# Gated delta rule, forgetting attention, and product-key expert retrieval transformer layer

A Trainium2 kernel in raw Bass, and a series of changes to it. Each change is traced through the code, then its result is given.

The sequence of 1024 tokens is handled in two halves of 512. Each half runs projections, a chunked delta-rule recurrence over four chunks, softmax attention with decay, a gated mixing loop, a layer norm, and a product-key top-16 search. GpSimd then gathers the selected expert rows into `ringA` and `ringB`. VectorE forms the dot products, ScalarE the Gelu and the diagonal weights, and TensorE accumulates the weighted rows in banks 6 and 7; the first half's expert groups are interleaved with later work through `peer` calls under `if on:`. Every engine has its own program, and counting semaphores, many of them started at 1 by GpSimd, order the reuse of PSUM banks, ring slots and the shared `arena`.

## The inputs

The reference program's inputs, by name, type and shape:

~~~text
x: float32 [1, 1024, 1024]
w_in: float32 [1, 1024, 5648]
gdn_conv_w: float32 [1, 4, 1536]
gdn_a_log: float32 [1, 4]
gdn_dt_bias: float32 [1, 4]
gdn_norm_w: float32 [1, 128]
fox_f_bias: float32 [1, 8]
w_out_gdn: float32 [1, 512, 1024]
w_out_fox: float32 [1, 512, 1024]
w_o: float32 [1, 1024, 1024]
ln1_g: float32 [1, 1024]
ln1_b: float32 [1, 1024]
peer_wq: float32 [1, 1024, 2048]
peer_keys: float32 [1, 8, 2, 128, 128]
peer_u: float32 [1, 16384, 1024]
peer_v: float32 [1, 16384, 1024]
ln2_g: float32 [1, 1024]
ln2_b: float32 [1, 1024]
~~~

## The kernel

This version passes the check below. Parts that the changes do not touch are left out, as marked.

~~~python
import concourse.bass as bass
from concourse import mybir
from contextlib import ExitStack
F32 = mybir.dt.float32
U32 = mybir.dt.uint32
ALU = mybir.AluOpType
ACT = mybir.ActivationFunctionType
AX = mybir.AxisListType
D = 1024
SEQ = 1024
P = 128
KB = D // P
T = 512
HALVES = SEQ // T
TT = T // P
GH = 4
FH = 8
FD = 64
PH = 8
TOPK = 16
ALPHA = 2.0 ** 0.25
NEG = -3.0e38
ROWS = 96
BETA0, FOX0 = 32, 64
LEVELS = 6
UNIT = 2
UNITS = TOPK // UNIT
GROUPS = TT * PH
ARENA = 19000
I_QKV, I_Z, I_SM, I_FQK, I_FV, I_MIX, I_WO, I_PQ = 0, 12, 13, 14, 22, 23, 31, 33
ITEMS = 49
def build(nc, x, xT, w_qkv, w_z, w_sm, w_fqk, w_fv, w_mix, w_out, w_pq, conv_w, bias96, alog96,
          norm_w, ln, experts, out):
    ctx = ExitStack()
    with ctx:
        def sb(name, shape, dt=F32):
            return ctx.enter_context(nc.sbuf_tensor(name, shape, dt))
        def sem(name):
            return ctx.enter_context(nc.semaphore(name))
        def sems(name, n=2):
            return [sem(f"{name}{i}") for i in range(n)]
        def dram(name, *shape):
            return nc.dram_tensor(name, list(shape), F32, kind="Internal").ap()
        B = [ctx.enter_context(nc.psum_tensor(f"bank{i}", [P, 512], F32)) for i in range(8)]
        BY = B[6:8]
# ... lines 46 to 79 left out
            def __init__(self, at):
                self.at = at
            def take(self, *shape, rows=P):
                n = 1
                for s in shape:
                    n *= s
                v = arena[0:rows, self.at:self.at + n]
                self.at += n
                assert self.at <= ARENA, self.at
                if len(shape) == 2:
                    v = v.rearrange("p (a b) -> p a b", a=shape[0])
                if len(shape) == 3:
                    v = v.rearrange("p (a b c) -> p a b c", a=shape[0], b=shape[1])
                return v
# ... lines 94 to 115 left out
        MS = r.take(2, GH, P)
# ... lines 117 to 182 left out
        s_hc, s_yv, s_ys, s_y, s_out = sem("s_hc"), sem("s_yv"), sem("s_ys"), sem("s_y"), sem("s_out")
        block = ctx.enter_context(nc.Block())
        def item(n, w):
            return wslot[:, n % 2, 0:w * 128].rearrange("p (k c) -> p k c", k=w)
        def wide(n):
            return wslot[:, n % 2, :].rearrange("p (k c) -> p k c", k=KB)
        def flat(v):
            return v.rearrange("p a b -> p (a b)")
        def slots(hf, u):
            if hf == 0 or u < 4:
                return [ringA[:, UNIT * (u % 4) + k, :] for k in range(UNIT)]
            return [ringB[:, UNIT * (u - 4) + k, :] for k in range(UNIT)]
        def uses(hf, b, u):
            if hf == 0:
                return u % 4, 2 * b + u // 4
            return (u, b + 2 * GROUPS) if u < 4 else (u, b)
        @block.sync
        def _(sp):
            for dst, src, s in ((cw[:, :, :], conv_w, s_fst[0]), (bias_c[:, :], bias96, s_fst[1]),
                                (alog_c[:, :], alog96, s_out), (normB[:, :], norm_w.to_broadcast([P, P]), s_load)):
                sp.dma_start(dst, src).then_inc(s, 16)
            for k in range(2):
                sp.dma_start(ln2B[:, k, :], ln[2 + k:3 + k, :].to_broadcast([P, D])).then_inc(s_load, 16)
            def load(n, dst, src, i=0):
                if n >= 2:
                    sp.wait_ge(s_wdone, n - 1 + 2 * i)
                sp.dma_start(dst, src).then_inc(s_w[n % 2], 16)
            def load_pairs(first, w, src, at, count):
                with sp.Fori(0, count // 2) as i:
                    for j in range(2):
                        n = first + at + j
                        load(n, item(n, w), src[bass.ds(2 * i + (at + j), 1)].rearrange("a p k c -> p (a k) c"), i)
            for hf in range(HALVES):
# ... lines 216 to 237 left out
                sp.wait_ge(s_rowst, 16 * (hf + 1))
                sp.wait_ge(s_zst, 16 * (hf + 1))
                sp.wait_ge(s_fvst, 16 * (hf + 1))
                for j in range(2):
                    sp.wait_ge(s_fst[j], 16 + 160 * (hf + 1))
                sp.wait_ge(s_rTe, hf + 1)
                with sp.Fori(0, TT) as c:
                    sp.wait_ge(g["og"], 1 + c + TT * hf)
                    for dst, r0 in ((gB, 0), (bB, BETA0)):
                        for h in range(GH):
                            sp.dma_start(dst[:, h, :], d_rows[r0 + h:r0 + h + 1, bass.ds(c * P + hf * T, P)]
                                         .to_broadcast([P, P])).then_inc(s_gb, 16)
                    sp.dma_start(qkvt, d_qkv[:, :, bass.ds(c * P + hf * T, P)].rearrange("a p t -> p a t")
                                 ).then_inc(s_gb, 16)
                    sp.dma_start(zt, d_z[bass.ds(c * P + hf * T, P), :]).then_inc(s_gb, 16)
                sp.wait_ge(g["oT"], 1 + TT * (hf + 1))
                W = T * (hf + 1)
                with sp.Fori(0, FH // 2) as i:
                    for j in range(2):
                        sp.wait_ge(s_attd[j], 1 + i + 4 * hf)
                        sp.dma_start(qh[:, j, :], d_fqk[bass.ds(2 * i, 1), FD * j:FD * (j + 1), half]
                                     .rearrange("a p t -> p (a t)")).then_inc(s_att[j], 16)
                        sp.dma_start(kh[:, j, 0:W], d_fqk[bass.ds(2 * i + 1, 1), FD * j:FD * (j + 1), 0:W]
                                     .rearrange("a p t -> p (a t)")).then_inc(s_att[j], 16)
                        sp.dma_start(vh[:, j, 0:W // P, :], d_fv[0:W, bass.ds(i * P + FD * j, FD)]
                                     .rearrange("(k p) d -> p k d", p=P)).then_inc(s_att[j], 16)
                        sp.dma_start(cB[:, j, 0:W], d_rows[bass.ds(2 * i + (FOX0 + j), 1), 0:W]
                                     .to_broadcast([P, W])).then_inc(s_att[j], 16)
                for j in range(2):
                    sp.wait_ge(s_attd[j], 1 + 4 * (hf + 1))
                sp.dma_start(xTm, xT[:, half].rearrange("(k p) t -> p k t", p=P)).then_inc(s_xTm, 16)
# ... lines 269 to 271 left out
                sp.wait_ge(s_wdone, n0 + I_WO)
                for j in range(2):
                    sp.wait_ge(s_mix[j], 1 + 4 * (hf + 1))
                sp.dma_start(xn, x[half, :].rearrange("(t p) d -> p t d", p=P)).then_inc(s_xn, 16)
                for k in range(2):
                    sp.dma_start(ln1B[:, k, :], ln[k:k + 1, :].to_broadcast([P, D])).then_inc(s_xn, 16)
                for j in range(2):
                    load(n0 + I_PQ + j, item(n0 + I_PQ + j, 9), w_pq[j])
                sp.wait_ge(s_h1, TT * (hf + 1))
                sp.dma_start(d_h1[half, :].rearrange("(t p) d -> p t d", p=P), h1).then_inc(s_h1st, 16)
                load_pairs(n0 + I_PQ, 9, w_pq, 2, 14)
            sp.wait_ge(s_out, 16 + 16 * TT * HALVES)
        @block.gpsimd
        def _(pool):
            for s in (*s_fev, *s_raw, *s_conv, *s_silu, *s_attd, *s_sc, s_T, s_O, s_Te, s_Oe, *s_mix, *s_pqe,
                      *s_sce, *s_top, *s_pv, s_yadd, g["lp"], g["S"], g["og"], g["oT"], s_diag, s_wgt):
                pool.sem_inc(s, 1)
            pool.memset(ones[:, :], 1.0)
            pool.memset(ident[:, :], 0.0)
            pool.memset(state[:, :, :], 0.0)
            pool.memset(halo[:, :, :], 0.0)
            pool.memset(fcarry[:, :], 0.0)
            pool.memset(eps_l2[:, :], 1e-6)
            pool.memset(negup[:, :], 1e30)
            pool.iota(iota16[:, :], [[1, TOPK]], base=0, channel_multiplier=0, allow_small_or_imprecise_dtypes=True)
            pool.drain()
            pool.affine_select(out=ident[:, :], in_=ident[:, :], compare_op=ALU.not_equal, fill=1.0, base=0,
                               pattern=[[-1, P]], channel_multiplier=1)
            pool.affine_select(out=incl[:, :], in_=ones[:, :], compare_op=ALU.is_ge, fill=0.0, base=0,
                               pattern=[[1, P]], channel_multiplier=-1)
            pool.affine_select(out=strict[:, :], in_=ones[:, :], compare_op=ALU.is_gt, fill=0.0, base=0,
# ... lines 303 to 321 left out
            for hf in range(HALVES):
                def stage(b):
                    pool.tensor_copy(istage[:, :], eidx[:, hf, :, :, :].rearrange("p t h k -> p (t h) k")
                                     [:, bass.ds(b, 1), :].rearrange("p a k -> p (a k)")).then_inc(s_stage, 1)
                def gates(b):
                    pool.tensor_copy(gcur[:, :], gate[:, hf, :, :, :].rearrange("p t h k -> p (t h) k")
                                     [:, bass.ds(b, 1), :].rearrange("p a k -> p (a k)")).then_inc(s_stage, 1)
                def gather(b, u):
                    k = slice(UNIT * u, UNIT * (u + 1))
                    r, used = uses(hf, b, u)
                    pool.wait_ge(s_pv[r], used + 1)
                    pool.tensor_tensor(icur[:, k], istage[:, k], izero[:, :], ALU.add).then_inc(s_idx, 1)
                    pool.wait_ge(s_idx, 2 * UNITS * b + (2 * UNITS * GROUPS * hf + 2 * u + 1))
                    pool.tensor_tensor(ispare[:, :], izero[:, :], izero[:, :], ALU.add).then_inc(s_idx, 1)
                    for n, slot in enumerate(slots(hf, u)):
                        c = UNIT * u + n
                        pool.indirect_dma_start(
                            out=slot, out_offset=None, in_=experts,
                            in_offset=bass.IndirectOffsetOnAxis(ap=icur[:, c:c + 1], axis=0),
                        ).then_inc(s_gat[r], 16)
                def weigh(b, u):
                    k = slice(UNIT * u, UNIT * (u + 1))
                    pool.wait_ge(s_gel, UNITS * b + (UNITS * GROUPS * hf + u + 1))
                    pool.tensor_tensor(wgt[:, k], gel[:, k], gcur[:, k], ALU.mult).then_inc(s_wgt, 1)
                ahead = 4 if hf == 0 else UNITS
                pool.wait_ge(s_sel, PH * (hf + 1))
                if hf:
                    pool.wait_ge(s_h1st, 16 * (hf + 1))
                    pool.wait_ge(s_wdone, ITEMS * HALVES)
                pool.wait_ge(s_idx, 2 * UNITS * GROUPS * hf) if hf else None
                stage(0)
                pool.wait_ge(s_stage, 2 * GROUPS * hf + 1)
                for u in range(ahead):
                    gather(0, u)
                def group(b, more):
                    pool.wait_ge(s_wgt, UNITS * b + (UNITS * GROUPS * hf + 1))
                    gates(b)
                    for u in range(UNITS):
                        if u + ahead == UNITS and more:
                            pool.wait_ge(s_idx, 2 * UNITS * b + 2 * UNITS * (GROUPS * hf + 1))
                            stage(b + 1)
                            pool.wait_ge(s_stage, 2 * b + (2 * GROUPS * hf + 3))
                        elif u == 0:
                            pool.wait_ge(s_stage, 2 * b + (2 * GROUPS * hf + 2))
                        if u == 0:
                            weigh(b, 0)
                        if u + 1 < UNITS:
                            weigh(b, u + 1)
                        v = u + ahead
                        if v < UNITS:
                            gather(b, v)
                        elif more:
                            gather(b + 1, v - UNITS)
                with pool.Fori(0, GROUPS - 1) as b:
                    group(b, True)
                group(GROUPS - 1, False)
        @block.scalar
        def _(act):
            act.wait_ge(s_const, 1)
            act.wait_ge(s_load, 16 * 3)
            act.wait_ge(s_fst[0], 16)
            act.wait_ge(s_fst[1], 16)
            act.wait_ge(s_out, 16)
            act.activation(alog_c[:, :], alog_c[:, :], ACT.Exp).then_inc(s_cst2, 1)
            def peer(hf, b, u0, u1):
                for u in range(u0, u1):
                    k = slice(UNIT * u, UNIT * (u + 1))
                    n = UNITS * b + (UNITS * GROUPS * hf + u + 1)
                    act.wait_ge(s_dot, n)
                    act.activation(gel[:, k], dots[:, k], ACT.Gelu).then_inc(s_gel, 1)
                    act.wait_ge(s_wgt, n + 1)
                    if u >= 2:
                        r, used = uses(hf, b, u - 2)
                        act.wait_ge(s_pv[r], used + 2)
                    for c in range(UNIT * u, UNIT * (u + 1)):
                        last = act.activation(diag[:, c % (2 * UNIT), :], ident[:, :], ACT.Copy, scale=wgt[:, c:c + 1])
                    last.then_inc(s_diag, 1)
            def group_end(hf, b):
                for u in (UNITS - 2, UNITS - 1):
                    r, used = uses(hf, b, u)
                    act.wait_ge(s_pv[r], used + 2)
            def load_h(tile):
                act.dma_start(h_cur[:, :], d_h1[bass.ds(tile * P, P), :]).then_inc(s_hc, 16)
            def tile_end(tile, more=True):
                act.wait_ge(s_yv, tile + 1)
                act.activation(pmv[:, 1:2], pmv[:, 1:2], ACT.Sqrt).then_inc(s_ys, 1)
                act.wait_ge(s_y, tile + 1)
                act.dma_start(out[bass.ds(tile * P, P), :], Y[:, :]).then_inc(s_out, 16)
                if more:
                    load_h(tile + 1)
            def store_block(j, n_blk, dst):
                act.dma_start(dst, fst[:, j, :]).then_inc(s_fst[j], 16)
            for hf in range(HALVES):
# ... lines 415 to 455 left out
                with act.Fori(0, 2) as i:
                    for j in range(4):
# ... lines 458 to 460 left out
                        act.activation(fst[:, r, :], B[r][:, :], ACT.Copy,
                                       scale=(FD ** -0.5 if r == 0 else 1.0)).then_inc(s_fev[r], 1)
                        act.wait_ge(s_fev[r], 2 * i + (2 + j // 2 + 4 * hf))
                        act.dma_start(d_fqk[bass.ds(4 * i + j, 1), :, half].rearrange("a p t -> p (a t)"),
# ... lines 465 to 481 left out
                with act.Fori(0, TT) as c:
                    tau = c + (TT * hf + 1)
                    act.wait_ge(g["ssum"], tau)
                    for k in range(2):
                        act.activation(flat(nr[:, 4 * k:4 * k + 4, :]), B[k][:, :],
                                       ACT.Sqrt, bias=eps_l2[:, :]).then_inc(g["norm"], 1)
                    act.wait_ge(g["diff"], tau)
                    act.activation(egB, gB, ACT.Exp)
                    act.activation(DT, DT, ACT.Exp)
# ... lines 491 to 493 left out
                    if on:
                        peer(0, 8 + 2 * c, 0, 2)
                    act.wait_ge(g["prod"], tau)
                    for h in range(GH):
                        act.activation(kd[:, h, :], B[2][:, h * P:(h + 1) * P], ACT.Copy, scale=gd[:, h:h + 1])
                        last = act.activation(vb[:, h, :], B[3][:, h * P:(h + 1) * P], ACT.Copy,
                                              scale=colS[:, BETA0 + h:BETA0 + h + 1])
                    last.then_inc(g["scaled"], 1)
                    act.wait_ge(g["t0p"], tau)
                    act.activation(flat(Tm), B[1][:, :], ACT.Copy).then_inc(g["t0"], 1)
                    for l in range(LEVELS):
                        act.wait_ge(g["lp"], c * LEVELS + (TT * hf * LEVELS + l + 2))
                        act.activation(flat(Pm), B[4][:, :], ACT.Copy).then_inc(g["lpe"], 1)
                        if on:
                            peer(0, 8 + 2 * c, l + 2, l + 3)
                    if on:
                        group_end(0, 8 + 2 * c)
                    act.wait_ge(g["wu"], tau)
                    act.activation(flat(wT), B[1][:, :], ACT.Copy).then_inc(g["wte"], 1)
                    if on:
                        peer(0, 9 + 2 * c, 0, 3)
                    act.wait_ge(g["o"], tau)
                    act.activation(flat(o), B[4][:, :], ACT.Copy)
                    act.drain()
                    act.activation(osq, o, ACT.Square).then_inc(g["osq"], 1)
                    if on:
                        peer(0, 9 + 2 * c, 3, 6)
                    act.wait_ge(g["ss"], tau)
                    act.activation(rs4, ss, ACT.Sqrt).then_inc(g["rt"], 1)
                    act.wait_ge(g["ogt"], tau)
                    act.activation(oTg[:, :, bass.ds(c * P, P)],
                                   B[0][:, :].rearrange("p (a b) -> p a b", a=GH), ACT.Copy).then_inc(g["oT"], 1)
                    if on:
                        peer(0, 9 + 2 * c, 6, 8)
# ... lines 528 to 532 left out
                    def softmax(m):
                        nk = 4 * hf + m % 4 + 1
                        act.wait_ge(s_sc[m % 2], 4 * it + (m // 2 + 2))
                        act.activation(sx[:, m % 2, 0:nk * P], sx[:, m % 2, 0:nk * P], ACT.Exp,
                                       bias=nm[:, m % 2:m % 2 + 1],
                                       accum_out=rsum[:, m % 2:m % 2 + 1]).then_inc(s_ex[m % 2], 1)
# ... lines 539 to 551 left out
                    if on:
                        group_end(0, 16 + i)
                for tt in range(TT):
                    act.wait_ge(s_OT, 4 * hf + tt + 1)
                    act.activation(oTf[:, :, tt * P:(tt + 1) * P],
                                   B[4 + tt % 2][:, :].rearrange("p (a b) -> p a b", a=4), ACT.Copy).then_inc(s_OTe, 1)
                with act.Fori(0, 4) as i:
                    for j in range(2):
                        it = i + (4 * hf + 1)
                        act.wait_ge(s_ga[j], it)
                        act.wait_ge(s_mix[j], it)
                        act.activation(sg[:, j, 0, :], B[3 * j][:, :], ACT.Sigmoid).then_inc(s_sga[j], 1)
                        act.wait_ge(s_gb2[j], it)
                        act.activation(sg[:, j, 1, :], B[3 * j + 2][:, :], ACT.Sigmoid).then_inc(s_sg[j], 1)
                        if on:
                            peer(0, 20 + i, *((0, 2), (2, 8))[j])
                    if on:
                        group_end(0, 20 + i)
                if on:
                    tile_end(2)
                for tt in range(TT):
                    act.wait_ge(s_var, 4 * hf + tt + 1)
                    act.activation(mv[:, 1:2], mv[:, 1:2], ACT.Sqrt).then_inc(s_std, 1)
                for tt in range(TT):
                    act.wait_ge(s_hT, 4 * hf + tt + 1)
                    for k in range(2):
                        last = act.activation(h1T[:, 4 * k:4 * k + 4, tt * P:(tt + 1) * P],
                                              B[2 * (tt % 2) + k][:, :].rearrange("p (a b) -> p a b", a=4), ACT.Copy)
                    last.then_inc(s_hTe, 1)
                with act.Fori(0, PH) as i:
                    it = i + (PH * hf + 1)
# ... lines 583 to 585 left out
                    for j in range(2):
                        act.wait_ge(s_scr[j], it)
                        act.wait_ge(s_top[j], it)
                        act.activation(sc[:, j, :, :], B[2 + j][:, :].rearrange("p (a b) -> p a b", a=TT),
                                       ACT.Copy).then_inc(s_sce[j], 1)
                        if on:
                            peer(0, 24 + i, 2 * j, 2 * j + 2)
# ... lines 593 to 610 left out
        def _(dve):
# ... lines 612 to 619 left out
            def top16(vals, v16, i16):
                dve.max(v16[:, 0:8], vals)
                dve.drain()
                dve.max_index(i16[:, 0:8].bitcast(U32), v16[:, 0:8], vals)
                dve.drain()
                dve.match_replace(vals, v16[:, 0:8], vals, NEG)
                dve.drain()
                dve.max(v16[:, 8:16], vals)
                dve.drain()
                dve.max_index(i16[:, 8:16].bitcast(U32), v16[:, 8:16], vals)
# ... lines 630 to 644 left out
            def peer(hf, b, u0, u1):
                for u in range(u0, u1):
                    r, used = uses(hf, b, u)
                    dve.wait_ge(s_gat[r], 16 * UNIT * used + 16 * UNIT)
                    for n, slot in enumerate(slots(hf, u)):
                        c = UNIT * u + n
                        last = dve.tensor_tensor_reduce(
                            out=slot[:, 0:D], in0=slot[:, 0:D], in1=h_cur[:, :], scale=1.0, scalar=0.0,
                            op0=ALU.mult, op1=ALU.add, accum_out=dots[:, c:c + 1])
                    last.then_inc(s_dot, 1)
            def group_end(hf, b):
                dve.drain()
                r, used = uses(hf, b, UNITS - 1)
                dve.wait_ge(s_pv[r], used + 2)
                for k in range(2):
                    last = dve.tensor_tensor(Y[:, k * 512:(k + 1) * 512], Y[:, k * 512:(k + 1) * 512],
                                             BY[k][:, :], ALU.add)
                last.then_inc(s_yadd, 1)
            def tile_start(tile):
                dve.wait_ge(s_hc, 16 * tile + 16)
                dve.wait_ge(s_out, 16 * tile + 16)
                dve.tensor_scalar(Y[:, :], h_cur[:, :], ALPHA, None, ALU.mult)
            def tile_end(tile):
                dve.drain()
                layernorm(Y[:, :], ln2B, pst, pmv, s_yv, s_ys, tile + 1).then_inc(s_y, 1)
            for hf in range(HALVES):
# ... lines 671 to 699 left out
                V, A, E, U, L, XS = sm
# ... lines 701 to 757 left out
                with dve.Fori(0, TT) as c:
# ... lines 759 to 773 left out
                    dve.tensor_tensor(kbT, kn, bB, ALU.mult).then_inc(g["qk"], 1)
                    dve.wait_ge(g["exps"], tau)
                    dve.tensor_tensor(DT, DT, incl[:, None, :].to_broadcast([P, GH, P]), ALU.mult)
                    dve.tensor_tensor(qg, qn, egB, ALU.mult)
# ... lines 778 to 782 left out
                    dve.drain()
                    dve.wait_ge(g["prod"], tau)
                    dve.tensor_tensor(flat(MT), B[4][:, :], flat(DTs), ALU.mult)
                    dve.drain()
# ... lines 787 to 792 left out
                    dve.tensor_tensor(flat(QK), B[5][:, :], flat(DT), ALU.mult)
                    dve.wait_ge(g["scaled"], tau)
                    for h in range(GH):
                        last = dve.tensor_scalar(kbg[:, h, :], B[2][:, h * P:(h + 1) * P], be[:, h:h + 1], None, ALU.mult)
                    last.then_inc(g["kbg"], 1)
                    dve.drain()
                    dve.wait_ge(g["t0"], tau)
                    for l in range(LEVELS):
                        if l:
# ... lines 802 to 811 left out
                    if on:
                        group_end(0, 8 + 2 * c)
                    dve.wait_ge(g["wu"], tau)
                    dve.tensor_copy(flat(u), B[2][:, :])
                    dve.drain()
                    dve.wait_ge(g["ws"], tau)
                    dve.tensor_tensor(flat(vn), flat(u), B[3][:, :], ALU.subtract).then_inc(g["vn"], 1)
                    if on:
                        peer(0, 9 + 2 * c, 0, 3)
                    dve.wait_ge(g["o"], tau)
                    for h in range(GH):
                        last = dve.scalar_tensor_tensor(state[:, h, :], state[:, h, :], egB[:, h, P - 1:P],
                                                        B[5][:, h * P:(h + 1) * P], ALU.mult, ALU.add)
                    last.then_inc(g["S"], 1)
                    if on:
                        peer(0, 9 + 2 * c, 3, 6)
                    dve.wait_ge(g["osq"], tau)
                    dve.tensor_reduce(ss, osq, AX.X, ALU.add)
                    dve.drain()
                    dve.tensor_scalar(ss, ss, 1.0 / P, 1e-6, ALU.mult, ALU.add).then_inc(g["ss"], 1)
                    dve.wait_ge(g["rt"], tau)
                    dve.reciprocal(rs4, rs4)
                    dve.drain()
                    for h in range(GH):
                        dve.scalar_tensor_tensor(og[:, h, :], o[:, h, :], rs4[:, h:h + 1], normB[:, :], ALU.mult, ALU.mult)
                    dve.drain()
                    dve.tensor_tensor(flat(og), flat(og), zt, ALU.mult).then_inc(g["og"], 1)
                    if on:
                        peer(0, 9 + 2 * c, 6, 8)
                        group_end(0, 9 + 2 * c)
                if on:
                    tile_end(1)
                    tile_start(2)
                dve.wait_ge(g["oT"], 1 + TT * (hf + 1))
                with dve.Fori(0, FH // 2) as i:
                    it = i + 4 * hf
                    def scores(m):
                        j, qt, r = m // 4, m % 4, m % 2
                        nk = 4 * hf + qt + 1
                        if qt == 0:
                            dve.wait_ge(s_att[j], 64 * it + 64)
                            dve.tensor_tensor(cBd, cB[:, j, hf * T:(hf + 1) * T].rearrange("p (a b) -> p a b", a=TT),
                                              negup[:, None, :].to_broadcast([P, TT, P]), ALU.add)
                            dve.drain()
                        dve.wait_ge(s_S[r], 4 * it + (m // 2 + 1))
                        dve.wait_ge(s_T, 8 * it + max(m, 1))
                        n_full = (nk - 1) * P
                        for k0 in range(0, n_full, 512):
                            k1 = min(n_full, k0 + 512)
                            dve.tensor_tensor(sx[:, r, k0:k1], B[2 * r + k0 // 512][:, 0:k1 - k0], cB[:, j, k0:k1],
                                              ALU.subtract)
                        off = n_full % 512
                        dve.tensor_tensor(sx[:, r, n_full:n_full + P], B[2 * r + n_full // 512][:, off:off + P],
                                          cBd[:, qt, :], ALU.subtract)
                        dve.drain()
                        dve.tensor_reduce(nm[:, r:r + 1], sx[:, r, 0:nk * P], AX.X, ALU.max, negate=True).then_inc(s_sc[r], 1)
# ... lines 868 to 910 left out
                with dve.Fori(0, PH) as i:
                    for j in range(2):
                        dve.wait_ge(s_sce[j], i + (PH * hf + 2))
                        dve.memset(tv[:, j, :, :], NEG)
                        dve.drain()
                        for tt in range(TT):
                            top16(sc[:, j, tt, :], tv[:, j, tt, :], ti[:, j, tt, :])
                        dve.drain()
                        dve.tensor_copy(tf[:, j, :, :], ti[:, j, :, :].bitcast(U32)).then_inc(s_top[j], 1)
                        if on:
                            peer(0, 24 + i, 2 * j, 2 * j + 2)
# ... lines 922 to 974 left out
        def _(pe):
            pe.wait_ge(s_const, 1)
            def peer(hf, b, u0, u1):
                for u in range(u0, u1):
                    if u == 0:
                        pe.wait_ge(s_yadd, b + (GROUPS * hf + 1))
                    pe.wait_ge(s_diag, UNITS * b + (UNITS * GROUPS * hf + u + 2))
                    r, used = uses(hf, b, u)
                    for m, slot in enumerate(slots(hf, u)):
                        c = UNIT * u + m
                        for n in range(2):
                            last = pe.matmul(BY[n][:, :], diag[:, c % (2 * UNIT), :],
                                             slot[:, D + n * 512:D + (n + 1) * 512],
                                             start=(c == 0), stop=(c == TOPK - 1))
                    last.then_inc(s_pv[r], 1)
            def block_mm(bank, w, rhs, nk=KB, k0=0):
                for k in range(nk):
                    last = pe.matmul(bank[:, :], w[:, k0 + k, :], rhs[:, k, :], start=(k == 0), stop=(k == nk - 1))
                return last
            def natural(n, call, hf, lhs, between=None):
                pe.wait_ge(s_w[n % 2], 16 * (n // 2 + 1))
                w = wide(n)
                for tt in range(TT):
                    pe.wait_ge(s_natev[tt % 2], 8 * hf + 2 * call + tt // 2)
                    for k in range(KB):
                        last = pe.matmul(B[2 + tt % 2][:, :], lhs[:, k, tt * P:(tt + 1) * P], w[:, k, :],
                                         start=(k == 0), stop=(k == KB - 1))
                    last.then_inc(s_nat, 1)
                    if between:
                        between(tt)
                pe.drain().then_inc(s_wdone, 1)
            def transpose4(bank, src):
                for h in range(4):
                    last = pe.transpose(bank[:, h * P:(h + 1) * P], src[:, h, :], ident[:, :])
                return last
            def heads(bank, lhs, rhs):
                for h in range(GH):
                    last = pe.matmul(bank[:, h * P:(h + 1) * P], lhs[:, h, :], rhs[:, h, :], start=True, stop=True)
                return last
            for hf in range(HALVES):
# ... lines 1015 to 1051 left out
                        if on and j:
                            peer(0, 4 + i, 2 * j - 2, 2 * j)
                    if on:
                        peer(0, 4 + i, 6, 8)
                natural(n0 + I_FV, 1, hf, xTs, (lambda tt: peer(0, 6, 2 * tt - 2, 2 * tt) if tt else None) if on else None)
                for k in range(2):
                    pe.wait_ge(s_natev[k], 8 * hf + 4)
                    pe.wait_ge(s_fev[k], 1 + 4 * (hf + 1))
                if on:
                    peer(0, 6, 6, 8)
                    peer(0, 7, 0, 8)
                with pe.Fori(0, TT) as c:
                    tau = c + (TT * hf + 1)
                    lev = c * LEVELS
                    pe.wait_ge(g["sq"], tau)
                    pe.wait_ge(g["oT"], tau)
                    for k in range(2):
                        last = pe.matmul(B[k][:, :], ones[:, :], flat(sq[:, 4 * k:4 * k + 4, :]), start=True, stop=True)
                    last.then_inc(g["ssum"], 1)
                    pe.wait_ge(g["qk"], tau)
                    pe.wait_ge(g["exps"], tau)
                    transpose4(B[2], kn)
                    transpose4(B[3], vt)
                    heads(B[4], kn, kbT)
                    heads(B[5], kn, qn).then_inc(g["prod"], 1)
                    if on:
                        peer(0, 8 + 2 * c, 0, 2)
                    pe.wait_ge(g["x0"], tau)
                    transpose4(B[1], X).then_inc(g["t0p"], 1)
                    pe.wait_ge(g["t0"], tau)
                    for l in range(LEVELS):
                        pe.wait_ge(g["ms"], lev + (TT * hf * LEVELS + l + 1))
                        if l:
                            pe.wait_ge(g["lx"], lev + (TT * hf * LEVELS + l))
                        heads(B[4], MS[:, l % 2, :, :], Tm).then_inc(g["lp"], 1)
                        if on and l:
                            peer(0, 8 + 2 * c, l + 1, l + 2)
# ... lines 1089 to 1094 left out
                    pe.wait_ge(g["lx"], lev + (TT * hf * LEVELS + LEVELS))
                    pe.wait_ge(g["kbg"], tau)
                    heads(B[1], kbg, X)
                    heads(B[2], X, vb).then_inc(g["wu"], 1)
                    pe.wait_ge(g["wte"], tau)
                    pe.wait_ge(g["S"], c + (TT * hf + 1))
                    heads(B[3], wT, state).then_inc(g["ws"], 1)
                    pe.wait_ge(g["vn"], tau)
                    for h in range(GH):
                        s = slice(h * P, (h + 1) * P)
                        pe.matmul(B[4][:, s], qg[:, h, :], state[:, h, :], start=True, stop=False)
                        pe.matmul(B[4][:, s], QK[:, h, :], vn[:, h, :], start=False, stop=True)
                    heads(B[5], kd, vn).then_inc(g["o"], 1)
                    if on:
                        peer(0, 9 + 2 * c, 0, 6)
                    pe.wait_ge(g["og"], tau + 1)
                    transpose4(B[0], og).then_inc(g["ogt"], 1)
                    if on:
                        peer(0, 9 + 2 * c, 6, 8)
                pe.wait_ge(g["oT"], 1 + TT * (hf + 1))
                with pe.Fori(0, FH // 2) as i:
                    it = i + 4 * hf
                    def qk_scores(m):
                        j, qt, r = m // 4, m % 4, m % 2
                        nk = 4 * hf + qt + 1
                        if qt == 0:
                            pe.wait_ge(s_att[j], 64 * it + 64)
                        pe.wait_ge(s_sc[r], 4 * it + (m // 2 + 1))
                        for k0 in range(0, nk * P, 512):
                            k1 = min(nk * P, k0 + 512)
                            last = pe.matmul(B[2 * r + k0 // 512][:, 0:k1 - k0], qh[:, j, qt * P:(qt + 1) * P],
                                             kh[:, j, k0:k1], start=True, stop=True)
                        last.then_inc(s_S[r], 1)
                    qk_scores(0)
                    for m in range(8):
# ... lines 1130 to 1150 left out
                    if tt >= 2:
                        pe.wait_ge(s_OTe, 4 * hf + tt - 1)
                    transpose4(B[4 + tt % 2], Osb[:, tt, :].rearrange("p (a b) -> p a b", a=4)).then_inc(s_OT, 1)
                pe.wait_ge(s_OTe, 4 * (hf + 1))
                pe.wait_ge(s_xTm, 16 * (hf + 1))
                with pe.Fori(0, 4) as i:
                    for j in range(2):
                        n = n0 + I_MIX + j
                        it = i + (4 * hf + 1)
                        pe.wait_ge(s_w[n % 2], 16 * i + 16 * (n // 2 + 1))
                        pe.wait_ge(s_mix[j], it)
                        w = item(n, 24)
                        block_mm(B[3 * j], w, xTm).then_inc(s_ga[j], 1)
                        block_mm(B[3 * j + 1], w, oTg, nk=4, k0=16)
                        block_mm(B[3 * j + 2], w, xTm, k0=8).then_inc(s_gb2[j], 1)
                        if on and j:
                            peer(0, 20 + i, 0, 2)
                        pe.wait_ge(s_sga[j], it)
                        block_mm(B[3 * j], w, oTf, nk=4, k0=20).then_inc(s_wdone, 1)
                    if on:
                        peer(0, 20 + i, 2, 8)
                for j in range(2):
                    pe.wait_ge(s_mix[j], 1 + 4 * (hf + 1))
                for nh in range(2):
                    natural(n0 + I_WO + nh, 2 + nh, hf, mixT)
                for k in range(2):
                    pe.wait_ge(s_natev[k], 8 * (hf + 1))
                for tt in range(TT):
                    pe.wait_ge(s_h1, 4 * hf + tt + 1)
                    if tt >= 2:
                        pe.wait_ge(s_hTe, 4 * hf + tt - 1)
                    for k in range(2):
                        last = transpose4(B[2 * (tt % 2) + k],
                                          h1[:, tt, k * 512:(k + 1) * 512].rearrange("p (a b) -> p a b", a=4))
                    last.then_inc(s_hT, 1)
                pe.wait_ge(s_hTe, 4 * (hf + 1))
                with pe.Fori(0, PH) as i:
# ... lines 1188 to 1192 left out
                    for j in range(2):
                        n = n0 + I_PQ + j
                        pe.wait_ge(s_pqe[j], i + (PH * hf + 2))
                        pe.wait_ge(s_sce[j], i + (PH * hf + 1))
                        for tt in range(TT):
                            last = pe.matmul(B[2 + j][:, tt * P:(tt + 1) * P], qp[:, j, tt * P:(tt + 1) * P],
# ... lines 1199 to 1206 left out
def kernel(x, w_in, gdn_conv_w, gdn_a_log, gdn_dt_bias, gdn_norm_w, fox_f_bias, w_out_gdn, w_out_fox,
# ... lines 1208 to 1211 left out
    def blocks(w, width):
        k, n = w.shape
        return np.ascontiguousarray(w.reshape(k // 128, 128, n // width, width).transpose(2, 1, 0, 3))
# ... lines 1215 to 1246 left out
    aps = {k: nc.dram_tensor("in_" + k, v.shape, mybir.dt.from_np(v.dtype), kind="ExternalInput").ap()
           for k, v in arrays.items()}
    out = nc.dram_tensor("out", (SEQ, D), F32, kind="ExternalOutput").ap()
# ... lines 1250 to 1253 left out
~~~

## The check

Each version is built for the chip and then run in the instruction-level simulator with its race detector on. The run must end, and the outputs must be finite and agree with the reference within bounds. A version can fail by a data race (a PSUM bank conflict among them), a semaphore race, a deadlock, NaN or inf, wrong values, a read of memory that it has not written, or a refusal by the build. The simulator fills memory that was never written with NaN and refuses most reads of bytes that still belong to an earlier tile.

## Change 1, to the kernel above

~~~diff
--- before.py
+++ after.py
@@ -1111,7 +1111,7 @@
                     transpose4(B[0], og).then_inc(g["ogt"], 1)
                     if on:
                         peer(0, 9 + 2 * c, 6, 8)
-                pe.wait_ge(g["oT"], 1 + TT * (hf + 1))
+                pe.wait_ge(g["oT"], TT * (hf + 1))
                 with pe.Fori(0, FH // 2) as i:
                     it = i + 4 * hf
                     def qk_scores(m):
@@ -1163,12 +1163,12 @@
                         block_mm(B[3 * j], w, xTm).then_inc(s_ga[j], 1)
                         block_mm(B[3 * j + 1], w, oTg, nk=4, k0=16)
                         block_mm(B[3 * j + 2], w, xTm, k0=8).then_inc(s_gb2[j], 1)
-                        if on and j:
-                            peer(0, 20 + i, 0, 2)
                         pe.wait_ge(s_sga[j], it)
                         block_mm(B[3 * j], w, oTf, nk=4, k0=20).then_inc(s_wdone, 1)
-                    if on:
-                        peer(0, 20 + i, 2, 8)
+                        if on and j:
+                            peer(0, 20 + i, 0, 4)
+                    if on:
+                        peer(0, 20 + i, 4, 8)
                 for j in range(2):
                     pe.wait_ge(s_mix[j], 1 + 4 * (hf + 1))
                 for nh in range(2):
~~~

The change lowers TensorE's wait on `g["oT"]` before the attention loop by one and moves its `peer` calls in the mixing loop behind the `s_sga` wait, split four and four. Two things are to be checked: whether `qk_scores(0)` writes `B[0]` only after ScalarE's last copy into `oTg`, and whether ScalarE reaches each `s_sga[j]` increment without needing a later `s_pv` increment.

`qk_scores(0)` has `qt == 0` and writes `B[0]`. ScalarE's copy into `oTg` reads `B[0]` and increments `g["oT"]`, which starts at 1 and gains four per half. In the first half TensorE's wait at 4 leaves the fourth copy open. Inside `qk_scores`, however, `pe.wait_ge(s_att[j], 64 * it + 64)` precedes the matmul. Its 64 come from four loads of 16 that SP issues after `sp.wait_ge(g["oT"], 1 + TT * (hf + 1))`, here 5. All four copies are complete before `B[0]` is written.

In pass 1 of the mixing loop TensorE increments `s_ga[1]` and `s_gb2[1]`, then waits for `s_sga[1]`. Before that increment ScalarE has only units 0 and 1 of the group, and `if u >= 2:` keeps them off `s_pv`. Their weights, `weigh(b, 0)` and `weigh(b, 1)`, precede `gather(b, 4)`, GpSimd's first wait on an `s_pv` increment of this group. ScalarE therefore reaches `s_sga[1]`. After it, TensorE finds `s_diag` for units 0 and 1, and each later ScalarE unit waits for the unit two back.

Verdict: it passes the check.

Result: the version passed the check.

## Change 2, to the kernel above

~~~diff
--- before.py
+++ after.py
@@ -195,7 +195,7 @@
         def uses(hf, b, u):
             if hf == 0:
                 return u % 4, 2 * b + u // 4
-            return (u, b + 2 * GROUPS) if u < 4 else (u, b)
+            return (u, b + GROUPS) if u < 4 else (u, b)
         @block.sync
         def _(sp):
             for dst, src, s in ((cw[:, :, :], conv_w, s_fst[0]), (bias_c[:, :], bias96, s_fst[1]),
~~~

The change makes `uses` return `b + GROUPS` instead of `b + 2 * GROUPS` for the first four units in the second half. Two things are to be checked: whether that number equals the earlier uses counted on `s_gat[r]` and `s_pv[r]`, and whether the `s_pv[r]` wait in `gather` holds each overwrite of a `ringA` slot until TensorE has read it.

In the first half `uses` sends units `u` and `u + 4` of a group to one semaphore, two uses a group. `GROUPS` is 32, so each of `s_pv[0]` to `s_pv[3]` goes from 1 to 65 over 64 uses. For group 0 of the second half the line now returns 32 instead of those 64.

`gather(0, 1)` there waits for `s_pv[1]` at 33, a value that unit 5 of group 15 already gave. It writes `ringA` slots 2 and 3, last read by TensorE's matmuls for unit 5 of group 31, the use that brings 65. GpSimd's `weigh(31, 7)` waits for unit 7's `s_gel`, which follows ScalarE's unit 6 wait on unit 4. That covers slots 0 and 1, not unit 5. The waits on `s_sel`, `s_h1st`, `s_wdone` and `s_idx` count selections, a store, weight items and index additions. Slot 2 can be overwritten while TensorE reads it.

VectorE's `s_gat` wait, 1056 against 2048 already counted, is short too, but it guards the read that comes after the gather.

Verdict: it fails with a data race.

Result: the version failed with a data race.

~~~text
RaceCondition: Single-core race (core 0)
WRITE(ringA) without proper synchronization with prior op READ(ringA) which is PE instruction #4093, but this WRITE is only synchronized with PE instructions through #4092. The current op is SDMA packets on SWDGE queue 0 (qPoolDynamic) engines 0,1,2,3,4,5,6,7,8,9,10,11,12,13,14,15 (#514 on engine 0).
Prior Instruction I-7211 :  PE Matmult wait:S[s_diag]>=R[PE_tmp_7208] out=[dt.float32@bank6_set:[[512, 128], [1, 512]]] in=[dt.float32@ringA_set+5120:[[16384, 128], [1, 512]], dt.float32@diag_set+256:[[512, 128], [1, 128]]] start_tensor_calc=False stop_tensor_calc=False tile_size=(128, 128) tile_position=(0, 0) 
[cut]
~~~

## Change 3, on top of change 1

~~~diff
--- before.py
+++ after.py
@@ -195,7 +195,7 @@
         def uses(hf, b, u):
             if hf == 0:
                 return u % 4, 2 * b + u // 4
-            return (u, b + 2 * GROUPS) if u < 4 else (u, b)
+            return (u, b + GROUPS) if u < 4 else (u, b)
         @block.sync
         def _(sp):
             for dst, src, s in ((cw[:, :, :], conv_w, s_fst[0]), (bias_c[:, :], bias96, s_fst[1]),
@@ -250,7 +250,7 @@
                     sp.dma_start(qkvt, d_qkv[:, :, bass.ds(c * P + hf * T, P)].rearrange("a p t -> p a t")
                                  ).then_inc(s_gb, 16)
                     sp.dma_start(zt, d_z[bass.ds(c * P + hf * T, P), :]).then_inc(s_gb, 16)
-                sp.wait_ge(g["oT"], 1 + TT * (hf + 1))
+                sp.wait_ge(g["oT"], TT * (hf + 1))
                 W = T * (hf + 1)
                 with sp.Fori(0, FH // 2) as i:
                     for j in range(2):
@@ -284,7 +284,7 @@
         @block.gpsimd
         def _(pool):
             for s in (*s_fev, *s_raw, *s_conv, *s_silu, *s_attd, *s_sc, s_T, s_O, s_Te, s_Oe, *s_mix, *s_pqe,
-                      *s_sce, *s_top, *s_pv, s_yadd, g["lp"], g["S"], g["og"], g["oT"], s_diag, s_wgt):
+                      *s_sce, *s_top, *s_pv, s_yadd, g["lp"], g["S"], g["og"], s_diag, s_wgt):
                 pool.sem_inc(s, 1)
             pool.memset(ones[:, :], 1.0)
             pool.memset(ident[:, :], 0.0)
@@ -363,10 +363,7 @@
                             pool.wait_ge(s_stage, 2 * b + (2 * GROUPS * hf + 3))
                         elif u == 0:
                             pool.wait_ge(s_stage, 2 * b + (2 * GROUPS * hf + 2))
-                        if u == 0:
-                            weigh(b, 0)
-                        if u + 1 < UNITS:
-                            weigh(b, u + 1)
+                        weigh(b, u)
                         v = u + ahead
                         if v < UNITS:
                             gather(b, v)
@@ -564,7 +561,7 @@
                         act.wait_ge(s_gb2[j], it)
                         act.activation(sg[:, j, 1, :], B[3 * j + 2][:, :], ACT.Sigmoid).then_inc(s_sg[j], 1)
                         if on:
-                            peer(0, 20 + i, *((0, 2), (2, 8))[j])
+                            peer(0, 20 + i, 4 * j, 4 * j + 4)
                     if on:
                         group_end(0, 20 + i)
                 if on:
@@ -842,7 +839,7 @@
                 if on:
                     tile_end(1)
                     tile_start(2)
-                dve.wait_ge(g["oT"], 1 + TT * (hf + 1))
+                dve.wait_ge(g["oT"], TT * (hf + 1))
                 with dve.Fori(0, FH // 2) as i:
                     it = i + 4 * hf
                     def scores(m):
@@ -1064,7 +1061,6 @@
                     tau = c + (TT * hf + 1)
                     lev = c * LEVELS
                     pe.wait_ge(g["sq"], tau)
-                    pe.wait_ge(g["oT"], tau)
                     for k in range(2):
                         last = pe.matmul(B[k][:, :], ones[:, :], flat(sq[:, 4 * k:4 * k + 4, :]), start=True, stop=True)
                     last.then_inc(g["ssum"], 1)
~~~

The change lowers the second-half count in `uses`, drops the initial increment of `g["oT"]` and TensorE's per-tile wait on it, adjusts other `g["oT"]` waits, and reorders `weigh` and ScalarE's `peer`. Two things are to be checked: whether `uses` matches the earlier increments of `s_gat[r]` and `s_pv[r]`, and whether the `g["ssum"]` matmuls write `B[0]` only after ScalarE's previous copy into `oTg`.

The first half puts two units of each of 32 groups on each of the first four `s_gat[r]` and `s_pv[r]`, 64 uses. For units 0 to 3 of the second half `uses` now returns `b + 32`, so group 0's `gather` waits for 33 on a semaphore that the first half runs to 65, and `ringA` slots lose their guard. That branch needs `hf` = 1; the chunk loop of the first half runs earlier.

There TensorE transposes `og` into `B[0]` and increments `g["ogt"]`; ScalarE's copy into `oTg` then reads `B[0]` and signals through `g["oT"]`. TensorE goes on to chunk `c = 1`, whose `ones` matmul writes `B[0]` behind `pe.wait_ge(g["sq"], tau)` alone. The chunk's loads need `g["og"]`, raised before the transposes. Through `g["rt"]` that increment reaches back to ScalarE's `Sqrt` into `rs4`, one instruction before the copy. TensorE looks at `g["oT"]` again only after the loop. The Trainium skill's PSUM page says two engines on one bank and quadrant collide without arbitration; this write is unordered against that read.

Verdict: it fails with a data race.

Result: the version failed with a data race.

~~~text
PsumBankConflict: PSUM bank conflict (core 0): PE WRITE(bank0) and the earlier Activation READ(bank0) both use PSUM bank 0, partitions 0-31, and nothing orders them: the earlier instruction is Activation instruction #94 and engine PE is only synchronized with Activation instructions through #93. Two engines may not access one 2048-byte PSUM bank within the same 32-partition quadrant at the same time, reads included and whether or not their bytes overlap (here partitions 0-127 on Activation and 0-127 on PE): the bank is one single-ported RAM per partition and the hardware does not arbitrate. On trn2 the NEFF runs to completion and NRT reports TRAINIUM_NC_ERROR_TYPE_PSUM_COLLISION (NRT_EXEC_COMPLETED_WITH_ERR, code 1004), a colliding read can return corrupted data and a colliding Activation or DVE write is mostly dropped; measured for every pairing of a PE write, an Activation read or write and a DVE read or write in one block, clean across quadrants and across banks. Order the two with a semaphore wait, or put them on different banks. (neuron-cc's scheduler fences such pairs, in a pass concourse does not run; Tile serializes the accesses to each PSUM bank.)
[cut]
~~~
